# A change to a kernel

A Trainium2 kernel in raw Bass. Each change is traced through the code before it is run; then its result is given, and at the end why.

## The inputs

From the reference program:

~~~python
D_MODEL = 1024
BATCH = 1
SEQ = 512
DEPTH = 2
DEC_BATCH = 1
DEC_SEQ = 256
PAST_LEN = 128
N_META = 16
RMS_EPS = 1e-6
NEG = -1e30
M_HEADS = 4
M_DK = 128
M_DV = 256
M_CHUNK = 64
M_PAD = M_CHUNK - N_META
M_QK_W = M_HEADS * M_DK
M_V_W = M_HEADS * M_DV
M_IN_W = 2 * M_QK_W + 2 * M_V_W + 4 * M_HEADS
D_HEADS = 8
D_HD = 64
D_QK_W = D_HEADS * 2 * D_HD
D_V_W = D_HEADS * 2 * D_HD
D_IN_W = 2 * D_QK_W + D_V_W
ROPE_THETA = 500000.0
ROPE_DIM = D_HD // 4
Q_BLOCK = 128
FF = -(-8 * D_MODEL // (3 * 256)) * 256
N_M_LAYERS = (DEPTH + 1) // 2
N_D_LAYERS = DEPTH // 2
kernel_name = "hybrid_bidir_mlstm_diffattn_encoder"
_drawn_inputs = setup_inputs
def setup_inputs(seed: int = 0) -> dict:
    key = jax.random.key(seed)
    ks = jax.random.split(key, 24)
    f32 = jnp.float32
    def nrm(k, shape, scale):
        return jax.random.normal(k, shape, f32) * scale
    fg_off = jnp.concatenate([jnp.zeros((M_HEADS,), f32), jnp.linspace(3.0, 6.0, M_HEADS, dtype=f32),
                              jnp.zeros((M_HEADS,), f32), jnp.linspace(3.0, 6.0, M_HEADS, dtype=f32)])
    return {
        "x_prompt": nrm(ks[0], (BATCH, SEQ, D_MODEL), 1.0),
        "x_sample": nrm(ks[1], (DEC_BATCH, DEC_SEQ, D_MODEL), 1.0),
        "meta_tokens": nrm(ks[2], (N_META, D_MODEL), 1.0),
        "norm_mix": 1.0 + nrm(ks[3], (DEPTH, D_MODEL), 0.05),
        "norm_ffn": 1.0 + nrm(ks[4], (DEPTH, D_MODEL), 0.05),
        "m_w_in": nrm(ks[5], (N_M_LAYERS, D_MODEL, M_IN_W), D_MODEL ** -0.5),
        "m_b_gate": fg_off[None, :] + nrm(ks[6], (N_M_LAYERS, 4 * M_HEADS), 0.1),
        "m_g_head": 1.0 + nrm(ks[7], (N_M_LAYERS, M_DV), 0.05),
        "m_w_out": nrm(ks[8], (N_M_LAYERS, M_V_W, D_MODEL), M_V_W ** -0.5),
        "d_w_in": nrm(ks[9], (N_D_LAYERS, D_MODEL, D_IN_W), D_MODEL ** -0.5),
        "d_g_q": 1.0 + nrm(ks[10], (N_D_LAYERS, D_HD), 0.05),
        "d_g_k": 1.0 + nrm(ks[11], (N_D_LAYERS, D_HD), 0.05),
        "d_lam_q1": nrm(ks[12], (N_D_LAYERS, D_HD), 0.1),
        "d_lam_k1": nrm(ks[13], (N_D_LAYERS, D_HD), 0.1),
        "d_lam_q2": nrm(ks[14], (N_D_LAYERS, D_HD), 0.1),
        "d_lam_k2": nrm(ks[15], (N_D_LAYERS, D_HD), 0.1),
        "d_g_sub": 1.0 + nrm(ks[16], (N_D_LAYERS, 2 * D_HD), 0.05),
        "d_w_out": nrm(ks[17], (N_D_LAYERS, D_V_W, D_MODEL), D_V_W ** -0.5),
        "ffn_w_in": nrm(ks[18], (DEPTH, D_MODEL, 2 * FF), D_MODEL ** -0.5),
        "ffn_w_out": nrm(ks[19], (DEPTH, FF, D_MODEL), FF ** -0.5),
    }
def setup_inputs(seed=0):
    import zlib
    import numpy as np
    out = dict(_drawn_inputs(seed))
    spreads = {}
    factors = {'d_lam_q2': 200.0, 'd_lam_q1': 2.996}
    for name, (base, spread) in spreads.items():
        noise = np.random.default_rng([zlib.crc32(name.encode()), seed]).standard_normal(out[name].shape)
        drawn = base * np.exp(spread * noise) if base else spread * noise
        out[name] = __import__('jax').numpy.asarray(drawn.astype(out[name].dtype))
    for name, factor in factors.items():
        out[name] = (out[name] * factor).astype(out[name].dtype)
    return out
~~~

## The kernel

This version passes the check below. Parts that the changes do not touch are left out, as marked.

~~~python
import math
from contextlib import ExitStack
import concourse.bass as bass
from concourse import mybir
F32 = mybir.dt.float32
F32R = mybir.dt.float32r
ALU = mybir.AluOpType
ACT = mybir.ActivationFunctionType
AX = mybir.AxisListType
P = 128
D = 1024
KT = D // P
META = 16
LENS = (META + 512, META + 256)
T = sum(LENS)
HT = T // 2
KP = KT // 2
SEGS = ((0, LENS[0] - META, META), (LENS[0] - META, T - 2 * META, LENS[0] + META))
TQ = T - 2 * META
# ... lines 20 to 23 left out
M_HEADS, M_DK, M_DV = 4, 128, 256
D_HEADS, D_HD = 8, 64
EPS = 1e-6
FAR = 1e30
LAMBDA_INIT = 0.8 - 0.6 * math.exp(-0.3)
ROPE_THETA, ROPE_DIM = 500000.0, D_HD // 4
TILES = [(s, t0, min(P, LENS[s] - a)) for s in (0, 1) for a in range(0, LENS[s], P)
# ... lines 31 to 36 stand in the diff
MIX0 = 0
OUT0 = MIX0 + 6 * M_HEADS
MIX1 = OUT0 + KT
OUT1 = MIX1 + 3 * D_HEADS
# ... lines 41 to 47 left out
YL_AT = {OUT0: 2 * M_HEADS, MIX1: 2 * M_HEADS, OUT1: 2 * M_HEADS + D_HEADS, FFN1: 2 * M_HEADS + D_HEADS}
# ... lines 49 to 145 left out
class Steps:
    def __init__(self, eng, sem):
        self.eng, self.sem, self.base, self.n = eng, sem, 0, 0
    def __call__(self, ins):
        ins.then_inc(self.sem, 1)
# ... lines 151 to 160 left out
def trunk(nc, x_prompt, x_sample, meta_tokens, norm_mix, norm_ffn, m_w_in, m_b_gate, m_g_head, m_w_out,
# ... lines 162 to 164 left out
    with ctx:
        def sb(name, shape, dt=F32, where=None):
            return (where or ctx).enter_context(nc.sbuf_tensor(name, shape, dt))
        def sem(name):
            return ctx.enter_context(nc.semaphore(name))
# ... lines 170 to 185 left out
        def place(at, *tensors):
            with ExitStack() as stack:
                if at:
                    sb(f"below_{tensors[0][0]}", [P, at // 4], F32, stack)
                return [sb(name, shape, dt, stack) for name, shape, dt in tensors]
# ... lines 191 to 193 left out
        SPLIT_X = 4 * 2 * KT * T
        xh, xl = place(0, ("xh", [P, KT, T], F32R), ("xl", [P, KT, T], F32R))
        yh, yl = place(Y_AT, ("yh", [P, KT, T], F32R), ("yl", [P, KT, T], F32R))
        spare, = place(Y_AT, ("spare", [P, 2, KT, T], F32))
        wk, = place(WK_AT, ("wk", [P, 9, T], F32))
        low_rows, = place(WK_AT, ("low_rows", [P, 2, T], F32R))
        wkf = wk[:, :, :].rearrange("p a b -> p (a b)")
        graw, gwh, gwl, prow = place(SPLIT_X, ("graw", [P, KT, 16], F32), ("gwh", [P, KT, P], F32R),
                                     ("gwl", [P, KT, P], F32R), ("prow", [NPAR, P], F32))
        vh, wt, ce, dd, rd, maskb = place(SPLIT_X, ("vh", [P, NT, M_DV + 2], F32R), ("wt", [P, 5, LENS[0] + P], F32),
                                   ("ce", [P, NT, 4], F32), ("dd", [P, 2, 2], F32), ("rd", [P, 2, 2], F32),
                                          ("maskb", [P, P], F32))
        wtl, = place(SPLIT_X + 4 * NT * (M_DV + 2), ("wtl", [P, 5, LENS[0] + P], F32R))
        vl_parts = [y[:, KT - 2:KT, :].rearrange("p a b -> p (a b)")[:, 0:len(tiles) * (M_DV + 2)]
                    .rearrange("p (i c) -> p i c", i=len(tiles)) for y, tiles in zip((yh, yl), OF_SEQ)]
        h_kept = nc.dram_tensor("h_kept", (P, KP, T), F32, kind="Internal").ap()
        h_first_kept = nc.dram_tensor("h_first_kept", (P, 2, T), F32, kind="Internal").ap()
        mrow, = place(WK_AT + 9 * ROW, ("mrow", [P, T], F32))
# ... lines 212 to 217 stand in the diff
            ("rsum", [P, NQ, 2], F32), ("ratio", [P, NQ], F32), ("lv", [P, 4, D_HD], F32), ("lam", [P, 8], F32),
            ("gsub", [P, 1], F32), ("gswap", [P, 2], F32), ("kd", [P, 2, 2 * META], F32))
        sx = [place(0, (f"sx{layer}", [P, KP * NPROD, 2, WIDTH[layer]], F32R))[0] for layer in range(2)]
        FX_AT = tuple(4 * 2 * NPROD * KP * w for w in WIDTH)
        fx = [place(FX_AT[layer], *((f"fx{layer}{odd}", [P, NPROD, 2, WIDTH[layer]], F32R) for odd in range(2)))
              for layer in range(2)]
        GU_AT = tuple(at + 4 * 2 * 2 * NPROD * w for at, w in zip(FX_AT, WIDTH))
        gt = [place(GU_AT[layer], *((f"gt{layer}{odd}", [P, 2 * WIDTH[layer]], F32) for odd in range(2))) for layer in range(2)]
        ut = [place(GU_AT[layer] + 4 * 4 * WIDTH[layer], *((f"ut{layer}{odd}", [P, 2 * WIDTH[layer]], F32) for odd in range(2)))
              for layer in range(2)]
        first_gate_up = [place(FX_AT[layer] + 4 * 2 * NPROD * WIDTH[layer], (f"gt_first{layer}", [P, 2 * WIDTH[layer]], F32),
                               (f"ut_first{layer}", [P, 2 * WIDTH[layer]], F32)) for layer in range(2)]
        w5h, w5l, raws = place(WK_AT + 7 * ROW + 192, ("w5h", [P, KP * P], F32R), ("w5l", [P, KP * P], F32R),
# ... lines 231 to 235 left out
        results, = place(0, ("results", [P, KT, TQ], F32))
        tsum, tsq, xe, xo, tx1, tx2 = zip(*(place(
            WK_AT, (f"tsum{layer}", [P, 2 * w], F32), (f"tsq{layer}", [P, 2 * w], F32), (f"xe{layer}", [P, 2 * w], F32),
            (f"xo{layer}", [P, 2 * w], F32), (f"tx1{layer}", [P, w], F32), (f"tx2{layer}", [P, w], F32))
            for layer, w in enumerate(WIDTH)))
        xe_other, sq_late = place(WK_AT + 4 * 5 * TQ, ("xe_other", [P, TQ], F32), ("sq_late", [P, TQ], F32))
        wrh, wrl = place(WK_AT + 9 * ROW - 2 * 4 * KT * P, ("wrh", [P, KT * P], F32R), ("wrl", [P, KT * P], F32R))
        ps = ctx.enter_context(nc.psum_tensor("ps", [P, 8, 512], F32))
        def pair(p, rows=P):
# ... lines 245 to 313 left out
        acc_o = ps[:, 5, P:2 * P]
        TAIL = LENS[0] - 512
# ... lines 316 to 322 left out
        turn_bank = ps[:, 3, :]
# ... lines 324 to 353 left out
        out_read, hidden_ready = sem("out_read"), sem("hidden_ready")
        pair_summed, pair_high, pair_low = sem("pair_summed"), sem("pair_high"), sem("pair_low")
        sums_copied = [sem("sums_copied0"), sem("sums_copied1")]
# ... lines 357 to 362 stand in the diff
        xf_ready, tx_ready, sxh_ready, sxl_ready = sem("xf_ready"), sem("tx_ready"), sem("sxh_ready"), sem("sxl_ready")
        qsq_ready, qks_done, qk_root = sem("qsq_ready"), sem("qks_done"), sem("qk_root")
        lt_ready, lt_turned, kn_ready = sem("lt_ready"), sem("lt_turned"), sem("kn_ready")
        va_turned, va_ready = sem("va_turned"), sem("va_ready")
        sc_ready, nb_ready, probs_ready, a_ready = sem("sc_ready"), sem("nb_ready"), sem("probs_ready"), sem("a_ready")
        a_turned, at_ready, o_done, o_ready, osq_ready, oroot = (sem(n) for n in ("a_turned", "at_ready", "o_done", "o_ready", "osq_ready", "oroot"))
# ... lines 369 to 407 left out
        def _(sp):
            def weights(n, slot, src, k=KT):
                sp.wait_ge(w_split, n - 1)
                sp.dma_start(raw[:, slot, 0:k * P].rearrange("p (k c) -> p k c", k=k),
                             src).then_inc(raw_in[slot], 16)
# ... lines 413 to 459 left out
            for r in range(XT):
                src = x_prompt[0, r * P:(r + 1) * P, :] if r < 4 else x_sample[0, (r - 4) * P:(r - 3) * P, :]
                sp.dma_start(wkf[:, r * D:(r + 1) * D], src).then_inc(x_in[r], 16)
                if r == 0:
                    sp.dma_start(wkf[0:META, XT * D:(XT + 1) * D], meta_tokens).then_inc(meta_in, 16)
# ... lines 465 to 487 left out
            sp.wait_ge(s_ready, M_HEADS * NT)
            sp.wait_ge(h_first_stored, 16)
            sp.dma_start(h[:, 0:2, :], h_first_kept).then_inc(h_first_back, 16)
            sp.wait_ge(pv_done, M_HEADS * NT)
# ... lines 492 to 520 left out
        def _(pool):
# ... lines 522 to 531 left out
            for k in range(KT):
                pool.tensor_tensor(spread[1][:, k], source[:, k], spread[0][:, k].bitcast(F32),
                                   ALU.subtract).then_inc(gate_split, 1)
            def pieces(columns):
                return [slice(a, min(a + 2 * P, columns)) for a in range(0, columns, 2 * P)]
            def split(n, slot, times, wait=True, k=KT):
# ... lines 538 to 541 left out
                for c in pieces(k * P):
                    ins = pool.tensor_copy(wh[:, slot, c], raw[:, slot, c])
                ins.then_inc(w_hi, 1)
                pool.wait_ge(w_hi, n + 1)
                for c in pieces(k * P):
                    ins = pool.tensor_tensor(wl[:, slot, c], raw[:, slot, c], wh[:, slot, c].bitcast(F32), ALU.subtract)
                ins.then_inc(w_split, 1)
# ... lines 549 to 567 left out
            def low_parts(layer):
                for n, (s, j) in enumerate(ORDER):
                    pool.wait_ge(prod_hi, NF * layer + n + 1)
                    columns = k_tiles_of(s) * P
                    for c in pieces(columns):
                        ins = pool.tensor_tensor(slot_of(n, 1)[:, c], raw_of(n)[:, c], slot_of(n, 0)[:, c].bitcast(F32),
                                                 ALU.subtract)
                    ins.then_inc(prod_split, 1)
# ... lines 576 to 585 left out
            def split_rest(q):
                n, part = REST1 + q, slice(q * 4 * P, (q + 1) * 4 * P)
                high, low = wrh[:, part], wrl[:, part]
                pool.wait_ge(o_turned, 2 * D_HEADS)
                pool.wait_ge(raw_in[q], 16 * (n // 2 + 1))
                for c in pieces(4 * P):
                    ins = pool.tensor_copy(high[:, c], raw[:, q, c])
                ins.then_inc(w_hi, 1)
                pool.wait_ge(w_hi, n + 1)
                for c in pieces(4 * P):
                    ins = pool.tensor_tensor(low[:, c], raw[:, q, c], high[:, c].bitcast(F32), ALU.subtract)
                ins.then_inc(w_split, 1)
            pool.wait_ge(prod_done, NF - 3)
            pool.wait_ge(w_hi, MIX1 + 1)
# ... lines 600 to 607 stand in the diff
                split(n, n % 2, n // 2 + 1)
                if n - MIX1 - 2 < 4 * N_PART - 2:
                    add_for_sum(1, n - MIX1 - 2)
# ... lines 611 to 623 left out
        def _(pe):
            def run_block(n, slot, p, xs=(xh, xl), k_tiles=KT, between={}, tokens="all", free=True, k0=0, k1=None,
# ... lines 626 to 630 left out
                parts = {"all": [(ps[:, 2 * p + half, 0:HT], half * HT, (half + 1) * HT) for half in range(2)],
                         "shared": [(flat(p)[:, a:b], META + a, META + b) for a, b in ((0, 512), (512, T - META))],
# ... lines 633 to 649 left out
            def sum_squares(count):
                pe.wait_ge(sq_summed, KT * count)
                src = {1: wk[:, 6, :], 2: tsum[0][:, :], 3: wk[:, 3, :]}[count]
# ... lines 653 to 659 left out
            def add_squares(src, first=False, last=False):
                for a, b, t in SEGS:
                    mm = pe.matmul(flat(3)[:, a:b], ones[:, :], src[:, a:b], start=first, stop=last,
                                   skip_group_check=True)
# ... lines 664 to 692 left out
            def product(layer, s, j, k0=0, k1=None):
# ... lines 694 to 708 left out
                for k in range(k0, k1 or tiles):
# ... lines 710 to 716 left out
                    for q, (low_w, low_x) in enumerate(((0, 0), (0, 1), (1, 0))):
                        x = (sx[layer][:, k * NPROD + j, low_x, :] if s in TILE_OF else
                             pair_factor(layer, OUT_PAIRS[OUT_OF[s][0]][0] + k, j, low_x))
                        mm = pe.matmul(product_bank(layer, s, j), slot_of(n, low_w)[:, k * P:(k + 1) * P], x,
                                       start=(j in OPENS and k + q == 0), stop=(k == tiles - 1 and q == 2),
                                       skip_group_check=True)
# ... lines 723 to 778 left out
            pe.transpose(ps[:, 5, 0:NPAR], prow[:, :], ident[0:NPAR, 0:NPAR]).then_inc(par_turned, 1)
# ... lines 780 to 801 left out
            def mlstm_head(hd, n, first=False, last=False):
# ... lines 803 to 824 left out
                def scores(j):
# ... lines 826 to 835 left out
                    for t, (k, q) in enumerate(((high_rows, high_rows), (high_rows, low_rows), (low_rows, high_rows))):
                        for a in range(0, LENS[s], columns):
                            mm = pe.matmul(flat(2)[0:tz, base + a:base + a + columns], k[:, 1, t0:t0 + tz],
                                           q[:, 0, START[s] + a:START[s] + a + columns], start=(t == 0), stop=(t == 2),
                                           skip_group_check=True)
                    mm.then_inc(s_ready, 1)
                def read_state(i):
# ... lines 843 to 848 left out
                    for d in range(2):
                        js = [j for j in tiles if (j <= i if d == 0 else j >= i)]
                        for j in js:
# ... lines 852 to 854 left out
                            high, low = weights_high(q, off + tz)[:, off:off + tz], wtl[:, q, off:off + tz]
                            for t, (w, v) in enumerate(((high, vh[:, j, :]), (high, vl(j)), (low, vh[:, j, :]))):
                                mm = pe.matmul(ps[0:tz, 4 + 2 * (i % 2) + d, 0:M_DV + 2], w, v,
                                               start=(j == js[0] and t == 0), stop=(j == js[-1] and t == 2),
                                               skip_group_check=True)
# ... lines 860 to 914 left out
            def key_sums(g, k, done=None):
# ... lines 916 to 919 left out
                keys = [lambda i=i: square_sum(i) for i in range(NQ, NQ + NT)]
# ... lines 921 to 924 left out
            def turn_key_roots(g, part):
# ... lines 926 to 930 left out
                for i in ((0, 1, 2, 3), (5, 6, 4, 7))[part]:
                    _, t0, tz = TILES[i]
                    mm = pe.transpose(turn_bank[:, t0 - base:t0 - base + tz], key_roots[0:tz, i * P:(i + 1) * P],
                                      ident[0:tz, 0:tz])
                mm.then_inc(lt_turned, 1)
            def turn_values(hd, n, part):
# ... lines 937 to 943 stand in the diff
                mm.then_inc(va_turned, 1)
            def turn_output(hd, odd, part):
                if part == 0:
# ... lines 947 to 950 left out
                for i in range(a, b):
                    mm = pe.transpose(turn_bank[:, (i - a) * P:(i - a + 1) * P], on(odd, i), ident)
                mm.then_inc(o_turned, 1)
            def attn_scores(hd, odd, i, first=False):
                s = Q_SEQ[i]
                keys = LENS[s]
# ... lines 957 to 961 left out
                def component(c, a, b):
                    rows = slice(D_HD * c, D_HD * (c + 1))
                    return pe.matmul(both[:, c, a:b], wk[rows, odd, i * P:(i + 1) * P],
                                     wk[rows, 2 + odd, START[s] + a:START[s] + b], start=True, stop=True)
                if keys > 512:
                    between = ps[:, 1, :].rearrange("p (c k) -> p c k", c=512 // TAIL)[:, 0:512 // TAIL:512 // TAIL - 1, :]
                    pe.matmul(between, wk[:, odd, i * P:(i + 1) * P], kd[:, odd, :], start=True, stop=True,
                              skip_group_check=True)
# ... lines 970 to 975 left out
            def turn_attention(hd, i, first):
# ... lines 977 to 979 left out
                for q, j in enumerate(OF_SEQ[Q_SEQ[i]]):
                    sz = TILES[j][2]
                    dst = ps[:, 4, q * P:(q + 1) * P] if sz == P else ps[0:sz, 5, 0:P]
                    mm = pe.transpose(dst, prob(i, 0)[:, q * P:q * P + sz], ident)
                mm.then_inc(a_turned, 1)
# ... lines 985 to 996 stand in the diff
                    if k0 == 0:
                        pe.wait_ge(acc_free, n)
# ... lines 999 to 1089 left out
            def rest(q, t, p):
                if t == 0:
                    pe.wait_ge(w_split, REST1 + q + 1)
                for k in range(EARLY_K, KT):
                    col = (4 * q + 2 * (k - EARLY_K) + t) * P
                    for w, x, part in ((wrh, yh, 0), (wrh, yl, 1), (wrl, yh, 2)):
                        for a, b, _ in SEGS:
                            mm = pe.matmul(flat(p)[:, a:b], w[:, col:col + P], x[:, k, a:b],
                                           start=(k == EARLY_K and part == 0), stop=(k == KT - 1 and part == 2),
                                           skip_group_check=True)
                mm.then_inc((rest_done, block_done)[t], 1)
            pe.wait_ge(probs_ready, D_HEADS * 2 * NQ)
# ... lines 1102 to 1124 left out
        def _(ve):
# ... lines 1126 to 1129 left out
            def evacuate_shared(n, p, dst):
                ve.wait_ge(block_done, n + 1)
                ve.tensor_tensor(dst[:, META:T], flat(p)[:, 0:T - META], rstd[:, META:T], ALU.mult)
                ve.tensor_tensor(dst[:, 0:META], flat(p)[:, 512:512 + META], rstd[:, 0:META], ALU.mult).then_inc(acc_free, 1)
            def evacuate_inner(n, p, dst, packed_rstd):
# ... lines 1135 to 1137 left out
                else:
                    for a, b, t in SEGS:
                        ins = ve.tensor_tensor(dst[:, a:b], flat(p)[:, a:b], rstd[:, t:t + b - a], ALU.mult)
                    ins.then_inc(acc_free, 1)
            def split_low(src, dst_h, dst_l, ready, done):
                ve.wait_ge(yh_ready, ready)
                ve.tensor_tensor(dst_l, src, dst_h.bitcast(F32), ALU.subtract).then_inc(done, 1)
# ... lines 1145 to 1174 left out
            def combinations(layer, at):
# ... lines 1176 to 1181 left out
                def low(j, src):
                    ve.wait_ge(sxh_ready, done + j + 1)
                    ve.tensor_tensor(sx[layer][:, k * NPROD + j, 1, :], src,
                                     sx[layer][:, k * NPROD + j, 0, :].bitcast(F32), ALU.subtract).then_inc(sxl_ready, 1)
# ... lines 1186 to 1194 left out
                ve.tensor_tensor(n1, xev[:, first], xev[:, second], ALU.subtract).then_inc(tx_ready, 1)
# ... lines 1196 to 1205 left out
                ve.scalar_tensor_tensor(n2, n1, -1.0, xod[:, second], ALU.mult, ALU.subtract).then_inc(tx_ready, 1)
                ve.tensor_tensor(xev[:, second], xod[:, second], xev[:, second], ALU.subtract).then_inc(tx_ready, 1)
# ... lines 1208 to 1215 left out
                ve.scalar_tensor_tensor(xod[:, first], n2, -1.0, xod[:, first], ALU.mult, ALU.subtract).then_inc(tx_ready, 1)
# ... lines 1217 to 1242 left out
            def low_and_squares(i):
                m, c = LAST_ORDER[i], i + KT * 2
                ve.wait_ge(xh_ready, KT + i + 1)
                ve.scalar_tensor_tensor(xl[:, m, :], h[:, m, :], par[:, MIXN + KT + m:MIXN + KT + m + 1],
                                        xh[:, m, :].bitcast(F32), ALU.mult, ALU.subtract).then_inc(xl_ready, 1)
# ... lines 1248 to 1253 left out
            def ffn(layer):
# ... lines 1255 to 1291 left out
                def even_difference(f):
                    gate, up = gate_up(layer, f)
                    ve.wait_ge(hidden_ready, hidden_done(layer, f))
                    ve.tensor_tensor(gate[:, second], up[:, first], up[:, second], ALU.subtract).then_inc(pair_summed, 1)
                def odd_differences(f):
# ... lines 1297 to 1299 left out
                    ve.scalar_tensor_tensor(pair_source(layer, b, T2), gate0[:, second], -1.0, up1[:, second],
                                            ALU.mult, ALU.subtract).then_inc(pair_summed, 1)
                    ve.tensor_tensor(gate1[:, second], up1[:, second], up0[:, second], ALU.subtract).then_inc(pair_summed, 1)
                def last_difference(f):
# ... lines 1304 to 1307 left out
                    ve.scalar_tensor_tensor(up0[:, first], pair_source(layer, b, T2), -1.0, up1[:, first],
                                            ALU.mult, ALU.subtract).then_inc(pair_summed, 1)
                def low(b, j):
                    ve.wait_ge(pair_high, pair_done(layer, b, j))
                    ve.tensor_tensor(pair_factor(layer, b, j, 1), pair_source(layer, b, j),
                                     pair_factor(layer, b, j, 0).bitcast(F32), ALU.subtract).then_inc(pair_low, 1)
                def add_out(s, j):
# ... lines 1315 to 1320 left out
                    ve.tensor_tensor(part, part, product_bank(layer, s, j),
                                     ALU.add if result_of(s, j)[0] >= 4 else ALU.subtract).then_inc(out_read, 1)
# ... lines 1323 to 1386 left out
            def fold_half(k, half):
                a, b = half * HT, (half + 1) * HT
                ve.wait_ge((half_xh, xh_ready)[half], k + 1)
                ve.scalar_tensor_tensor(xl[:, k, a:b], h[:, k, a:b], par[:, MIXN + k:MIXN + k + 1], xh[:, k, a:b].bitcast(F32),
                                        ALU.mult, ALU.subtract).then_inc((half_xl, xl_ready)[half], 1)
# ... lines 1392 to 1401 left out
            for s in range(2):
                ve.tensor_copy(h[:, :, START[s]:START[s] + META],
                               ps[:, 4, 0:KT * META].rearrange("p (k c) -> p k c", k=KT)).then_inc(h_ready, 1)
            ve.wait_ge(par_turned, 1)
            ve.tensor_copy(par[:, :], ps[:, 5, 0:NPAR]).then_inc(par_ready, 1)
# ... lines 1407 to 1440 left out
            for s in range(2):
# ... lines 1442 to 1445 left out
                for d in range(2):
                    src, dst = slice(32 + 64 * d, 36 + 64 * d), slice(64 * d, 64 * d + M_HEADS)
# ... lines 1448 to 1452 left out
            for s in range(2):
                for d in range(2):
                    rows = slice(64 * d, 64 * d + M_HEADS)
# ... lines 1456 to 1459 left out
            def mlstm_head(hd, n, first=False):
# ... lines 1461 to 1466 left out
                def query_key_lows():
                    for x in range(2):
                        ve.wait_ge(qk_high, hd * 2 + (x + 1))
                        ve.tensor_tensor(low_rows[:, x, :], wk[:, x, :], high_rows[:, x, :].bitcast(F32),
                                         ALU.subtract).then_inc(qk_low, 1)
# ... lines 1472 to 1499 left out
                def state_weights_low(j):
# ... lines 1501 to 1503 left out
                    rows = P if first and q == 4 else tz
                    ve.tensor_tensor(wtl[0:rows, q, 0:columns], wt[0:rows, q, 0:columns],
                                     weights_high(q, columns)[0:rows, :].bitcast(F32), ALU.subtract).then_inc(wtl_ready, 1)
                def values_low():
                    def low(a, b, rows, at_col, part):
                        ve.tensor_tensor(part[0:rows, :, 0:M_DV],
                                         flat(2)[0:rows, at_col:at_col + (b - a) * M_DV].rearrange("p (i c) -> p i c", i=b - a),
                                         vh[0:rows, a:b, 0:M_DV].bitcast(F32), ALU.subtract).then_inc(vl_ready, 1)
                    ve.wait_ge(vn_ready, hd * 3 + 1)
                    low(0, 4, P, 0, vl_parts[0][:, 0:4, :])
                    ve.wait_ge(vn_ready, hd * 3 + 3)
                    low(5, 7, P, 4 * M_DV, vl_parts[1][:, 0:2, :])
                    low(4, 5, META, 6 * M_DV, vl_parts[0][:, 4:5, :])
                    low(7, 8, META, 7 * M_DV, vl_parts[1][:, 2:3, :])
# ... lines 1518 to 1563 left out
                for i, (_, t0, tz) in enumerate(TILES):
                    ins = ve.tensor_scalar(hn(i)[0:tz, :], hn(i)[0:tz, :], rs[0:tz, i:i + 1], None, ALU.mult)
                ins.then_inc(hs_ready, 1)
# ... lines 1567 to 1603 left out
            def invert_key_roots(g, odd):
# ... lines 1605 to 1607 left out
                ve.tensor_copy(key_roots.rearrange("p (i f) -> p i f", i=2 * NT),
                               qkr[:, odd, 2 * NQ:].unsqueeze(2).to_broadcast([P, 2 * NT, D_HD])).then_inc(lt_ready, 1)
# ... lines 1610 to 1615 left out
            def normalise_k(g, odd, x, part):
                a, b = ((0, TILES[4][1]), (TILES[4][1], T))[part]
                rows, keys, at_col = ((slice(D_HD, P), slice(0, TAIL), slice(TAIL, 2 * TAIL)),
                                      (slice(0, D_HD), slice(512, LENS[0]), slice(0, TAIL)))[part]
                ve.wait_ge(lt_turned, g * 2 + (part + 1))
                v.wait()
                v(ve.tensor_tensor(kd[rows, odd, at_col], turn_bank[rows, keys.start - a:keys.stop - a], x[rows, keys], ALU.mult))
                v.wait()
                ve.tensor_tensor(x[:, a:b], turn_bank[:, 0:b - a], x[:, a:b], ALU.mult)\
# ... lines 1625 to 1631 left out
            def combine(hd, i):
                keys = LENS[Q_SEQ[i]]
                ve.wait_ge(probs_ready, hd * (2 * NQ) + (2 * i + 2))
                v(ve.reciprocal(rsum[:, i, :], sums[:, i, :]))
                v.wait()
                v(ve.scalar_tensor_tensor(ratio[:, i:i + 1], sums[:, i, 0:1], lam[:, 7:8], rsum[:, i, 1:2],
                                          ALU.mult, ALU.mult))
# ... lines 1639 to 1644 stand in the diff
            def scale_output(hd, odd):
                ve.wait_ge(oroot, hd + 1)
                v(ve.reciprocal(rs[:, 0:NQ], rs[:, 0:NQ]))
                v.wait()
                ve.wait_ge(o_ready, hd * NQ + NQ)
                for i in range(NQ):
                    ins = ve.tensor_scalar(on(odd, i), on(odd, i), rs[:, i:i + 1], None, ALU.mult)
                ins.then_inc(os_ready, 1)
            def deliver(hd, part):
# ... lines 1654 to 1658 left out
                ve.scalar_tensor_tensor(tile_of(yl, hd)[:, a:b], turn_bank[:, 0:b - a], gsub[:, 0:1],
                                        tile_of(yh, hd)[:, a:b].bitcast(F32), ALU.mult, ALU.subtract)\
                  .then_inc((ol_ready, yl_ready)[part], 1)
# ... lines 1662 to 1682 stand in the diff
                    rope_end(1, kx, hd + 1)
                combine(hd, 3)
                if last:
# ... lines 1686 to 1697 stand in the diff
                maxima(hd, odd, 5)
                if not last:
                    normalise_k(hd + 1, even, kx, 0)
                output(hd, odd, 3)
                if not last:
                    invert_query_roots(hd + 1, even)
# ... lines 1704 to 1709 stand in the diff
                    maxima(hd + 1, even, 0)
                if not first:
# ... lines 1712 to 1736 left out
            with ve.Fori(0, (D_HEADS - 2) // 2) as it:
                v.loop_start(it, A_PER)
                for sub in range(2):
# ... lines 1740 to 1745 stand in the diff
                deliver(D_HEADS - 1, part)
            for k in range(KP):
# ... lines 1748 to 1750 left out
        def _(sc):
            def high(src, dst, ready, done=yh_ready):
                sc.wait_ge(yt_ready, ready)
                sc.sem_inc(scalar_passed, 1)
                sc.activation(dst, src, ACT.Copy).then_inc(done, 1)
            def root(count):
                sc.wait_ge(norm_sum, count)
                dst, src = (two(rstd[:, :]), pair(3)) if count < 4 else (rstd[:, 0:TQ], packed_acc(3))
                sc.activation(dst, src, ACT.Sqrt, bias=epsc, scale=1.0 / D).then_inc(norm_root, 1)
            def high_part(layer, n):
# ... lines 1761 to 1771 left out
                sc.activation(slot_of(n, 0)[:, 0:columns], raw_of(n)[:, 0:columns], ACT.Copy).then_inc(prod_hi, 1)
            def product_copy(layer, f, j):
# ... lines 1774 to 1784 left out
                sc.activation(dst, product_bank(layer, s, j), ACT.Copy).then_inc(copy_ready, 1)
            def high_of_pair(layer, b, j):
# ... lines 1787 to 1798 left out
                sc.activation(pair_factor(layer, b, j, 0), pair_source(layer, b, j), ACT.Copy).then_inc(pair_high, 1)
            def combinations(layer, at):
# ... lines 1801 to 1816 left out
                def with_gain(m, dst):
# ... lines 1818 to 1826 left out
                    sc.activation(dst[:, :], h[:, m, 0:2 * w], ACT.Copy, scale=gain).then_inc(xf_ready, 1)
                def high(j, src):
                    sc.activation(sx[layer][:, k * NPROD + j, 0, :], src, ACT.Copy).then_inc(sxh_ready, 1)
# ... lines 1830 to 1887 left out
            def lambda_loads():
                sc.wait_ge(prod_split, NF - 3)
                for q, src in enumerate((d_lam_q1, d_lam_k1, d_lam_q2, d_lam_k2)):
                    sc.dma_start(lv[:, q, :], src.to_broadcast([P, D_HD])).then_inc(lam_in, 16)
# ... lines 1892 to 1898 left out
            def copy_result(t):
# ... lines 1900 to 1902 left out
                sc.activation(results[:, m, half_of(1, half)], ps[:, bank, 0:WIDTH[1]], ACT.Copy).then_inc(out_copied, 1)
            def ffn(layer):
# ... lines 1905 to 1910 left out
                for n in range(3, NF):
# ... lines 1912 to 1917 left out
                    elif layer == 0 and n >= NF - N_SLOT and n < NF - N_SLOT + 2:
# ... lines 1919 to 1921 left out
                        ins = sc.activation(wh[:, 0, part], raw[:, 0, part], ACT.Copy)
                        if n > NF - N_SLOT:
                            ins.then_inc(w_hi, 1)
# ... lines 1925 to 1963 left out
            for at_row, src in ((MIXN, norm_mix.rearrange("l (k p) -> (l k) p", p=P)),
                                (FFNN, norm_ffn.rearrange("l (k p) -> (l k) p", p=P)),
                                (GHEAD, m_g_head[0].rearrange("(k p) -> k p", p=P)), (GSUB, d_g_sub)):
                sc.dma_start(prow[at_row:at_row + src.shape[0], :], src).then_inc(params_in, 16)
            for at_row, src in ((GQ, d_g_q), (GK, d_g_k)):
                for c in range(2):
                    sc.dma_start(prow[at_row:at_row + 1, c * D_HD:(c + 1) * D_HD], src).then_inc(params_in, 16)
# ... lines 1971 to 1976 left out
            def keep_x(r, tiles):
                sc.wait_ge(x_turned, r + 1)
                t0 = META + r * P if r < 4 else LENS[0] + META + (r - 4) * P
                sc.activation(h[:, tiles, t0:t0 + P],
                              flat(X_PAIR[r % 2]).rearrange("p (k c) -> p k c", k=KT)[:, tiles, :],
                              ACT.Copy).then_inc(x_kept_odd, 1)
# ... lines 1983 to 2016 left out
            def query_key_high(n, x):
                sc.wait_ge(acc_free, n + (x + 1))
                sc.activation(high_rows[:, x, :], wk[:, x, :], ACT.Copy).then_inc(qk_high, 1)
# ... lines 2020 to 2026 left out
            def mlstm_head(hd, n, first=False):
# ... lines 2028 to 2030 left out
                for d in range(2):
                    sc.activation(two(wk[:, 2 + d, :]), pair(2 + d), ACT.Copy).then_inc(mrep_ready, 1)
                if not first:
                    query_key_high(n, 1)
                def values():
                    sc.wait_ge(v_turned, hd + 1)
                    sc.activation(vh[:, 0:4, 0:M_DV], flat(2)[:, 0:4 * M_DV].rearrange("p (i c) -> p i c", i=4),
                                  ACT.Copy).then_inc(vn_ready, 1)
                    sc.activation(vh[:, 5:7, 0:M_DV], flat(2)[:, 4 * M_DV:6 * M_DV].rearrange("p (i c) -> p i c", i=2),
                                  ACT.Copy).then_inc(vn_ready, 1)
                    sc.activation(vh[0:META, 4:8:3, 0:M_DV],
                                  flat(2)[0:META, 6 * M_DV:8 * M_DV].rearrange("p (i c) -> p i c", i=2),
                                  ACT.Copy).then_inc(vn_ready, 1)
                def decays(j):
# ... lines 2045 to 2048 left out
                    rows = wt[0:tz, q, :]
# ... lines 2050 to 2055 left out
                    for dst, src, d in ops:
                        ins = sc.activation(dst, src, ACT.Exp, bias=ce[0:tz, j, 2 * d:2 * d + 1], scale=-1.0)
                    ins.then_inc(e_ready, 1)
                def state_weights_high(j):
# ... lines 2060 to 2062 left out
                    rows = P if first and q == 4 else tz
                    sc.activation(weights_high(q, columns)[0:rows, :], wt[0:rows, q, 0:columns], ACT.Copy).then_inc(wth_ready, 1)
# ... lines 2065 to 2093 left out
                for c in range(2):
                    high(wk[:, c, :], yh[:, bass.ds(hd * 2 + c, 1), :].rearrange("p a b -> p (a b)"), hd * 2 + (c + 1))
# ... lines 2096 to 2104 left out
            def key_query_roots(g):
                sc.wait_ge(qks_done, g + 1)
                end = 2 * (NQ + NT - 1)
                for rows, a, b in ((P, 0, end), (META, end, end + 2)):
                    ins = sc.activation(qk2[0:rows, a:b], square_sums[0:rows, a:b], ACT.Sqrt,
                                        bias=epsc[0:rows, :], scale=1.0 / D_HD)
                ins.then_inc(qk_root, 1)
# ... lines 2112 to 2114 left out
            def values(g, odd, part):
                sc.wait_ge(va_turned, g * 2 + (part + 1))
                src = turn_bank.rearrange("p (i c) -> p i c", i=4)
                if part == 0:
# ... lines 2119 to 2125 stand in the diff
                    sc.wait_ge(nb_ready, hd * NQ + (i + 1))
                    sc.activation(prob(i, c)[:, 0:keys], scores_of(i)[:, c, :], ACT.Exp, bias=nb[:, i, c:c + 1],
                                  scale=qkr[:, odd, 2 * i + c:2 * i + c + 1], accum_out=sums[:, i, c:c + 1]).then_inc(probs_ready, 1)
# ... lines 2129 to 2136 stand in the diff
                    sc.wait_ge(osq_ready, hd * NQ + i)
                sc.activation(junk, on(odd, i), ACT.Square, accum_out=oss[:, odd, i:i + 1]).then_inc(osq_ready, 1)
            def deliver(hd, part):
# ... lines 2140 to 2142 left out
                sc.activation(tile_of(yh, hd)[:, a:b], turn_bank[:, 0:b - a], ACT.Copy, scale=gsub[:, 0:1])\
# ... lines 2144 to 2187 left out
            sc.wait_ge(attn_zeroed, 2)
# ... lines 2189 to 2223 left out
~~~

## The check

Each version is built for the chip and then run in the instruction-level simulator with its race detector on. The run must end, and the outputs must be finite and agree with the reference within bounds. A version can fail by a data race, a semaphore race, a deadlock, NaN or inf, wrong values, a read of memory that it has not written, or a refusal by the build. The simulator fills memory that was never written with NaN and refuses most reads of bytes that still belong to an earlier tile.

## Change 1, to the kernel above

~~~diff
--- before.py
+++ after.py
@@ -31,6 +31,8 @@
          for t0 in (sum(LENS[:s]) + a,)]
 START = (0, LENS[0])
 OF_SEQ = ([0, 1, 2, 3, 4], [5, 6, 7])
+SHORT = (4, 7)
+HIGH_AGAIN, LOW_ROWS = slice(32, 32 + META), slice(64, 64 + META)
 NT = len(TILES)
 NQ = TQ // P
 Q_SEQ = (0, 0, 0, 0, 1, 1)
@@ -212,6 +214,7 @@
         cq, ck, sq, sk, va, at = place(
             SPLIT_X, ("cq", [P, LENS[0]], F32), ("ck", [P, LENS[0]], F32), ("sq", [P, LENS[0]], F32),
             ("sk", [P, LENS[0]], F32), ("va", [P, 2, NT, P], F32), ("at", [P, 2, 5, P], F32))
+        va_r, at_r = place(SPLIT_X + 4 * 4 * LENS[0], ("va_r", [P, 2, NT, P], F32R), ("at_r", [P, 2, 5, P], F32R))
         qk2, qkr, oss, mx, nb, sums, rsum, ratio, lv, lam, gsub, gswap, kd = place(
             WK_AT + 9 * ROW, ("qk2", [P, 2 * (NQ + NT)], F32), ("qkr", [P, 2, 2 * (NQ + NT)], F32),
             ("oss", [P, 2, NQ], F32), ("mx", [P, NQ, 2], F32), ("nb", [P, NQ, 2], F32), ("sums", [P, NQ, 2], F32),
@@ -357,6 +360,7 @@
         sums_added = [sem("sums_added0"), sem("sums_added1")]
         sums_second = [sem("sums_second0"), sem("sums_second1")]
         sums_fourth = [sem("sums_fourth0"), sem("sums_fourth1")]
+        va_low, at_short, at_low = sem("va_low"), sem("at_short"), sem("at_low")
         maskb_in, attn_zeroed = sem("maskb_in"), sem("attn_zeroed")
         squares_taken = sem("squares_taken")
         copy_ready, sum_ready, um_ready, g_ready = sem("copy_ready"), sem("sum_ready"), sem("um_ready"), sem("g_ready")
@@ -600,8 +604,8 @@
             for c in pieces(KT * P):
                 ins = pool.tensor_tensor(wl[:, 0, c], raw[:, 0, c], wh[:, 0, c].bitcast(F32), ALU.subtract)
             ins.then_inc(w_split, 1)
-            for x in (at[:, :, :, :], va[:, :, :, :]):
-                pool.memset(x, 0.0).then_inc(attn_zeroed, 1)
+            for x in (at_r[:, :, 4, :], va_r[:, :, 4:8:3, :]):
+                pool.memset(x.bitcast(F32), 0.0).then_inc(attn_zeroed, 1)
             pool.wait_ge(prod_done, NF)
             split(MIX1 + 1, 1, MIX1 // 2 + 1)
             for n in range(MIX1 + 2, OUT1):
@@ -937,7 +941,7 @@
                 if part == 0:
                     pe.wait_ge(acc_free, n)
                 else:
-                    pe.wait_ge(va_ready, hd * 3 + 1)
+                    pe.wait_ge(va_ready, hd * 4 + 1)
                 for q, i in enumerate(((0, 1, 2, 3), (5, 6, 4, 7))[part]):
                     _, t0, tz = TILES[i]
                     mm = pe.transpose(turn_bank[0:tz, q * P:(q + 1) * P], v_raw[:, t0:t0 + tz], ident)
@@ -985,12 +989,16 @@
             def attend(hd, odd, i):
                 pe.wait_ge(at_ready, hd * NQ + (i + 1))
                 if i == 0:
-                    pe.wait_ge(va_ready, hd * 3 + 3)
-                js = OF_SEQ[Q_SEQ[i]]
-                for q, j in enumerate(js):
-                    mm = pe.matmul(acc_o, at[:, i % 2, q, :], va[:, odd, j, :],
-                                   start=(q == 0), stop=(j == js[-1]), skip_group_check=True)
-                mm.then_inc(o_done, 1)
+                    pe.wait_ge(va_ready, hd * 4 + 4)
+                *full, short = OF_SEQ[Q_SEQ[i]]
+                for q, j in enumerate(full):
+                    pe.matmul(acc_o, at[:, i % 2, q, :], va[:, odd, j, :], start=(q == 0), stop=False,
+                              skip_group_check=True)
+                if i == 0:
+                    pe.wait_ge(va_low, hd + 1)
+                pe.wait_ge(at_low, hd * NQ + (i + 1))
+                pe.matmul(acc_o, at_r[:, i % 2, 4, :], va_r[:, odd, short, :], start=False, stop=True,
+                          skip_group_check=True).then_inc(o_done, 1)
             def head(hd, odd, n, first=False, last=False):
                 even = 1 - odd
                 def keys_block(k0, k1):
@@ -1639,6 +1647,15 @@
                 v.wait()
                 ve.scalar_tensor_tensor(prob(i, 0)[:, 0:keys], prob(i, 1)[:, 0:keys], ratio[:, i:i + 1],
                                         prob(i, 0)[:, 0:keys], ALU.mult, ALU.add).then_inc(a_ready, 1)
+            def values_low(hd, odd):
+                ve.wait_ge(va_ready, hd * 4 + 4)
+                ve.tensor_tensor(va_r[HIGH_AGAIN, odd, 4:8:3, :],
+                                 turn_bank.rearrange("p (i c) -> p i c", i=4)[0:META, 2:4, :],
+                                 va_r[0:META, odd, 4:8:3, :].bitcast(F32), ALU.subtract).then_inc(va_low, 1)
+            def turned_low(hd, i):
+                ve.wait_ge(at_short, hd * NQ + (i + 1))
+                ve.tensor_tensor(at_r[LOW_ROWS, i % 2, 4, :], ps[0:META, 5, 0:P], at_r[0:META, i % 2, 4, :].bitcast(F32),
+                                 ALU.subtract).then_inc(at_low, 1)
             def output(hd, odd, i):
                 ve.wait_ge(o_done, hd * NQ + (i + 1))
                 ve.tensor_scalar(on(odd, i), acc_o, rsum[:, i, 0:1], None, ALU.mult).then_inc(o_ready, 1)
@@ -1662,21 +1679,26 @@
             def head(hd, odd, n, first=False, last=False):
                 even = 1 - odd
                 qx, kx = wk[:, even, 0:TQ], wk[:, 2 + even, :]
+                if not first:
+                    turned_low(hd - 1, NQ - 1)
                 combine(hd, 0)
                 maxima(hd, odd, 1)
                 if not first:
                     output(hd - 1, even, NQ - 1)
                 combine(hd, 1)
+                values_low(hd, odd)
                 if last:
                     add_tile(OUT1, EARLY[0], 3)
                 else:
                     evacuate(n, 3, kx)
+                turned_low(hd, 0)
                 maxima(hd, odd, 2)
                 output(hd, odd, 0)
                 if not last:
                     ve.wait_ge(acc_free, n + 1)
                     rope_start(1, kx)
                 combine(hd, 2)
+                turned_low(hd, 1)
                 maxima(hd, odd, 3)
                 output(hd, odd, 1)
                 if not last:
@@ -1686,12 +1708,14 @@
                     add_tile(OUT1 + 1, EARLY[1], 3)
                 else:
                     evacuate_inner(n + 1, 3, qx, False)
+                turned_low(hd, 2)
                 maxima(hd, odd, 4)
                 output(hd, odd, 2)
                 if not last:
                     ve.wait_ge(acc_free, n + 2)
                     rope_start(0, qx)
                     rope_end(0, qx, hd + 1)
+                turned_low(hd, 3)
                 combine(hd, 4)
                 if not last:
                     invert_key_roots(hd + 1, even)
@@ -1704,6 +1728,7 @@
                     normalise_k(hd + 1, even, kx, 1)
                 if not first:
                     scale_output(hd - 1, even)
+                turned_low(hd, 4)
                 if last:
                     add_tile(OUT1 + 2, EARLY[2], 3)
                 else:
@@ -1740,6 +1765,7 @@
                     head(it * 2 + (1 + sub), 1 - sub, it * 6 + (MIX1 + 6 + 3 * sub))
             v.loop_end((D_HEADS - 2) // 2, A_PER)
             head(D_HEADS - 1, 1, None, last=True)
+            turned_low(D_HEADS - 1, NQ - 1)
             output(D_HEADS - 1, 1, NQ - 1)
             scale_output(D_HEADS - 1, 1)
             for part in range(2):
@@ -2119,7 +2145,8 @@
                     sc.activation(va[:, odd, 0:4, :], src, ACT.Copy).then_inc(va_ready, 1)
                 else:
                     sc.activation(va[:, odd, 5:7, :], src[:, 0:2, :], ACT.Copy).then_inc(va_ready, 1)
-                    sc.activation(va[0:META, odd, 4:8:3, :], src[0:META, 2:4, :], ACT.Copy).then_inc(va_ready, 1)
+                    for rows in (slice(0, META), LOW_ROWS):
+                        sc.activation(va_r[rows, odd, 4:8:3, :], src[0:META, 2:4, :], ACT.Copy).then_inc(va_ready, 1)
             def exps(hd, odd, i):
                 keys = LENS[Q_SEQ[i]]
                 for c in range(2):
@@ -2129,8 +2156,11 @@
             def turned(hd, i):
                 sc.wait_ge(a_turned, hd * NQ + (i + 1))
                 full = len(OF_SEQ[Q_SEQ[i]]) - 1
-                sc.activation(at[:, i % 2, 0:full, :], ps[:, 4, 0:full * P].rearrange("p (q c) -> p q c", q=full), ACT.Copy)
-                sc.activation(at[0:META, i % 2, full, :], ps[0:META, 5, 0:P], ACT.Copy).then_inc(at_ready, 1)
+                sc.activation(at[:, i % 2, 0:full, :], ps[:, 4, 0:full * P].rearrange("p (q c) -> p q c", q=full),
+                              ACT.Copy).then_inc(at_ready, 1)
+                for rows in (slice(0, META), HIGH_AGAIN):
+                    ins = sc.activation(at_r[rows, i % 2, 4, :], ps[0:META, 5, 0:P], ACT.Copy)
+                ins.then_inc(at_short, 1)
             def squared(hd, odd, i):
                 sc.wait_ge(o_ready, hd * NQ + (i + 1))
                 if i:
~~~

### Trace

1. Hunks in order.
 - Constants: `SHORT`, `HIGH_AGAIN` = rows 32:48, `LOW_ROWS` = rows 64:80.
 - `va_r, at_r`: F32R names placed at `SPLIT_X + 4 * 4 * LENS[0]`.
 - Semaphores `va_low`, `at_short`, `at_low`.
 - Pool memsets shrink to `at_r[:, :, 4, :]` and `va_r[:, :, 4:8:3, :]`.
 - PE `turn_values` part 1 waits `va_ready` at hd*4+1.
 - `attend`: full tiles in F32, one F32R matmul for the short tile, all into `acc_o` (bank 5, columns 128:256).
 - DVE gains `values_low` (reads bank 3) and `turned_low` (reads bank 5), called at eight places.
 - ACT `values` writes the short rows twice. ACT `turned` increments `at_ready` after the bank 4 copy and `at_short` after two bank 5 copies.

2. Are the aliases exact? `cq, ck, sq, sk` take 4 tensors of 4*LENS[0] bytes per partition, 4*4*528 = 8448. `va` then takes 2*8*128*4 = 8192 bytes and `at` 2*5*128*4 = 5120. `va_r` and `at_r` start at the same 8448 offset with the same shapes. They match byte for byte, and no space is added.

3. Is the arithmetic right? `at_r` holds high at rows 0:16, high at 32:48, low at 64:80. `va_r` holds high at 0:16, low at 32:48, high at 64:80. The K=128 product is high·high + high·low + low·high; the remaining rows are zero. Only low·low is dropped, as in the three-term products elsewhere in the kernel.

4. Is every row written? `va` slots 0:4 and 5:7 get all 128 rows from ACT, and `at` slots 0:full get all 128. The short slots 4 and 7 of `va_r` and slot 4 of `at_r` are zeroed on all rows. For sequence 1, `full` = 2 and the short tile moves from slot 2 to slot 4 in both writer and reader. `sc.wait_ge(attn_zeroed, 2)` puts ACT after the memsets, and DVE waits on ACT's later increments. No NaN comes from here.

5. Operand legality. `values_low` has inputs `turn_bank` rows 0:16 (PSUM) and `va_r` rows 0:16 (SBUF), with output at row 32. That is one PSUM tensor input and one SBUF tensor input, with 4-byte types. `turned_low` is alike with output at row 64. The pool memset writes SBUF only. The starts 32 and 64 are quadrant starts. Whether the builder objects to zeros written through `bitcast(F32)` before an F32R matmul is not shown.

6. Counts of `va_ready`: part 0 gives 1, part 1 gives 1 + 2, so 4 per head. Head 0 reaches 4, head 3 reaches 16, head 7 reaches 32. The waits hd*4+1 and hd*4+4 fit. `at_low` gets one per (hd, i): `turned_low(hd, 0..4)` in the head and index 5 in the next head, or after the last head. That makes 48, in order. `at_short` likewise makes 48, and `va_low` makes 8.

7. Can DVE wait for itself? `turned_low(hd, 0)` follows `combine(hd, 0)`, which gives `a_ready`. Index 1 follows `combine(hd, 2)`, 2 follows `combine(hd, 3)`, and 3 precedes `combine(hd, 4)` but needs only combine 3. Each stands before the `output` of the same index where both are printed, and `output` needs the `o_done` that depends on `at_low`. No cycle appears in the printed order. Much of the PE and ACT head bodies, the place of `turn_values` included, is left out.

8. Reuse of the two-deep slots. `turned_low(hd, 2)` overwrites low rows of slot 0, last read by `attend(hd, 0)`. DVE has already passed `output(hd, 0)`, which waits on that `o_done`. At the head boundary, `turned_low(hd, 0)` comes after `output(hd - 1, 4)`, and `turned_low(hd, 1)` after `output(hd - 1, 5)`. These are ordered.

9. Bank 3. Could a later transpose overwrite `turn_bank` under `values_low`? Key roots wait for data that DVE makes in `invert_key_roots`, after `values_low`. Output turning of the previous head needs `scale_output`, also later on DVE. Their exact PE waits are left out, but the producing DVE order supports them.

10. Bank 5. Who touches it between the transpose and the end of `attend`? The short transpose puts its result at `ps[0:sz, 5, 0:P]`, and `acc_o` is `ps[:, 5, P:2 * P]`. These are different columns of one 2 KiB bank, and partitions 0:16 lie in the quadrant 0:32 that `acc_o` also covers.
 Before the change, ACT ran the bank 4 copy and then `at[0:META, i % 2, full, :] <- ps[0:META, 5, 0:P]` with `.then_inc(at_ready, 1)`. PE's `pe.wait_ge(at_ready, hd * NQ + (i + 1))` therefore put the first `acc_o` write after the bank 5 read.
 Now `at_ready` is attached to the bank 4 copy. ACT goes on with two reads of `ps[0:META, 5, 0:P]` and then increments `at_short`, which only DVE waits for.

11. Take hd=1, i=1. PE passes `at_ready` >= 8 as soon as the bank 4 copy ends. It then issues four F32 matmuls into `acc_o`, j = 0..3, without any further wait, as `va_ready` is waited only for i == 0. Meanwhile ACT is reading bank 5 for rows 0:16 and rows 32:48 of `at_r`. `pe.wait_ge(at_low, ...)` stands only before the fifth matmul. TensorE writes and ScalarE reads thus share bank 5, quadrant 0, with nothing between them.

12. The same interval holds `turned_low(1, 1)`, where DVE reads `ps[0:META, 5, 0:P]` once `at_short` is reached. The four full matmuls may still be writing bank 5, and no semaphore makes DVE wait for them or them for DVE. That is a second conflicting pair. It recurs for sequence 1 with two full matmuls.

13. Do disjoint columns excuse it? The Trainium skill's page on PSUM says a collision is by bank and 32-partition quadrant, disjoint columns included, between any two of TensorE, ScalarE and VectorE. It also says the hardware does not arbitrate. So the columns do not close it. Could an earlier PE wait cover it? It could wait on `at_short` or `at_low` of the same index before `attend`. Every printed use of these is in DVE or just before the last matmul. A hidden wait on an unrelated semaphore could order some index, but the semaphores are new and the diff shows all their uses.

14. Weighing. Arithmetic, zeroing, counts and slot reuse hold. The moved `at_ready` increment removes the order between ACT's bank 5 reads and PE's bank 5 writes, and `turned_low` adds a DVE reader in the same window. The overlap is expected from the first `attend` calls onward, before any output could be compared. The main doubt is whether the detector judges by bank or by bytes, since the bytes themselves are disjoint. The forecast is a PSUM bank conflict in bank 5, reported as a data race.

Verdict before the run: it fails with a data race (chance of passing: 30 in 100).

### Result

The version failed with a data race.

~~~text
PsumBankConflict: PSUM bank conflict (core 0): PE WRITE(ps) and the earlier Activation READ(ps) both use PSUM bank 5, partitions 0-31, and nothing orders them: the earlier instruction is Activation instruction #827 and engine PE is only synchronized with Activation instructions through #825.
Prior Instruction I-21058 : ACT Activation out=[dt.float32r@at_r_set+41472:[[1280, 16], [1, 128]]] in=[dt.float32@ps_set+2560:[[4096, 16], [1, 128]], 0, 1, 0] func=ActivationFunctionType.Copy  update:S[at_short]++1
Current Instruction I-10047 :  PE Matmult wait:S[va_ready]>=4 out=[dt.float32@ps_set+2688:[[4096, 128], [1, 128]]] in=[dt.float32@va_set:[[2048, 128], [1, 128]], dt.float32@at_set:[[1280, 128], [1, 128]]] start_tensor_calc=True stop_tensor_calc=False tile_size=(128, 128) tile_position=(0, 0) 
~~~

## Trying a fix

Steps 10 to 12 found it: PE's first `acc_o` matmul, I-10047, meets Activation #827, the `at_short` copy, in bank 5, while PE is synchronized through #825. PE must wait for `at_low` before that matmul; waiting for `at_short` alone would leave the DVE read uncovered.

~~~diff
--- before.py
+++ after.py
@@ -989,4 +989,5 @@
             def attend(hd, odd, i):
                 pe.wait_ge(at_ready, hd * NQ + (i + 1))
+                pe.wait_ge(at_low, hd * NQ + (i + 1))
                 if i == 0:
                     pe.wait_ge(va_ready, hd * 4 + 4)
@@ -997,5 +998,4 @@
                 if i == 0:
                     pe.wait_ge(va_low, hd + 1)
-                pe.wait_ge(at_low, hd * NQ + (i + 1))
                 pe.matmul(acc_o, at_r[:, i % 2, 4, :], va_r[:, odd, short, :], start=False, stop=True,
                           skip_group_check=True).then_inc(o_done, 1)
~~~

`turned_low` waits for `at_short`, which follows both ACT reads of bank 5, and raises `at_low` after its own read, so the moved wait puts every `acc_o` matmul behind all three. Counts stay unchanged, and no new PE work lies between the old and new wait. The main risk is a fault hidden so far: a deadlock between a `turned_low` placed behind an evacuation and the left-out PE order. A pass is more likely than not. Chance of passing: 72 in 100.

The patched version passed the check.

The run confirms that moving the `at_low` wait removes the reported conflict without the deadlock that the forecast feared; the patched version was not run on a chip. It cures the fault: ACT's reads and DVE's read of bank 5 now precede that index's `acc_o` matmuls. It gives up the overlap of the full-tile matmuls with those reads; the high and low split stays whole. The printed code shows no other place to mend.

## Why change 1 failed

The deciding rule is in the message and on the Trainium skill's PSUM page: two engines conflict per bank and 32-partition quadrant, disjoint columns included. The original kernel was protected because `at_ready` sat on the bank 5 copy. By that page a chip is harmed when the accesses overlap in time: `PSUM_COLLISION`, with status 1004 and mostly wrong data for the reader. Not run there.

The trace in hindsight. The forecast was right. Steps 10 and 11 decided it: the moved `at_ready` and the unguarded first matmuls. The run meets the pair already at hd 0, i 0; step 11's hd 1, i 1 is the same fault.

False: step 13, "Every printed use of these is in DVE or just before the last matmul"; ACT also increments `at_short`.

Step 12's DVE read against PE writes is real by the code, though not reported; the patched version keeps that read and orders it before the matmuls. Steps 7 and 9 leaned on left-out PE lines. The result settles step 14's doubt, since the checker judges by bank and partitions 0-31, and step 5's, since the build accepted the zeroed F32R slots.

To carry over. When a change moves a semaphore increment to an earlier instruction, or adds a reader after it, list every access of the same PSUM bank and quadrant, the added reader included, and check that any two accesses on different engines are still ordered, one way or the other.
